# A change to a kernel

A Trainium2 kernel in Tile. Each change is traced through the code before it is run; then its result is given, and at the end why.

## The inputs

From the reference program:

~~~python
D_MODEL = 1024
BATCH = 1
SEQ = 512
DEPTH = 2
N_MIXERS = 2
N_A_LAYERS = (DEPTH + 1) // 2
N_B_LAYERS = DEPTH // 2
HG_EXPAND = 128
HG_HEADS = D_MODEL // HG_EXPAND
HG_KDIM = HG_EXPAND
HG_VDIM = D_MODEL // HG_HEADS
HG_CHUNK = 32
ATT_HEAD_DIM = 128
ATT_HEADS = D_MODEL // ATT_HEAD_DIM
DILATED_GROUPS = ((128, 1), (512, 4), (2048, 16))
N_GROUPS = len(DILATED_GROUPS)
ATT_QKV_COLS = N_GROUPS * 3 * ATT_HEADS * ATT_HEAD_DIM
ROPE_THETA = 500000.0
ROPE_DIM = ATT_HEAD_DIM // 4
D_FF = -(-(8 * D_MODEL) // (3 * 256)) * 256
NORM_EPS = 1e-6
kernel_name = 'hybrid_hgrn2_dilated_attn_block'
_drawn_inputs = setup_inputs
def setup_inputs(seed: int = 0) -> dict:
    key = jax.random.key(seed)
    ks = jax.random.split(key, 16)
    D = D_MODEL
    nrm = jax.random.normal
    x = nrm(ks[0], (BATCH, SEQ, D), jnp.float32)
    c = nrm(ks[1], (BATCH, D), jnp.float32)
    offset = jax.random.randint(ks[2], (BATCH, 1), 0, 1024, dtype=jnp.int32)
    positions = offset + jnp.arange(SEQ, dtype=jnp.int32)[None, :]
    ada_w = nrm(ks[3], (DEPTH, D, 6 * D), jnp.float32) * (0.5 * D ** -0.5)
    ada_b = nrm(ks[4], (DEPTH, 6 * D), jnp.float32) * 0.02
    norm_g = 1.0 + 0.05 * nrm(ks[5], (DEPTH, 4, D), jnp.float32)
    hgrn_w_in = nrm(ks[6], (N_A_LAYERS, D, 4 * D), jnp.float32) * D ** -0.5
    hgrn_lower_bounds = 1.0 + 0.5 * nrm(ks[7], (N_A_LAYERS, D), jnp.float32)
    hgrn_norm_g = 1.0 + 0.05 * nrm(ks[8], (N_A_LAYERS, D), jnp.float32)
    hgrn_w_out = nrm(ks[9], (N_A_LAYERS, D, D), jnp.float32) * D ** -0.5
    attn_w_in = nrm(ks[10], (N_B_LAYERS, D, ATT_QKV_COLS), jnp.float32) * D ** -0.5
    attn_w_out = nrm(ks[11], (N_B_LAYERS, D, D), jnp.float32) * D ** -0.5
    ffn_w_in = nrm(ks[12], (DEPTH, D, 2 * D_FF), jnp.float32) * D ** -0.5
    ffn_w_out = nrm(ks[13], (DEPTH, D_FF, D), jnp.float32) * D_FF ** -0.5
    return {'x': x, 'c': c, 'positions': positions, 'ada_w': ada_w, 'ada_b': ada_b,
            'norm_g': norm_g, 'hgrn_w_in': hgrn_w_in, 'hgrn_lower_bounds': hgrn_lower_bounds,
            'hgrn_norm_g': hgrn_norm_g, 'hgrn_w_out': hgrn_w_out, 'attn_w_in': attn_w_in,
            'attn_w_out': attn_w_out, 'ffn_w_in': ffn_w_in, 'ffn_w_out': ffn_w_out}
def setup_inputs(seed=0):
    import zlib
    import numpy as np
    out = dict(_drawn_inputs(seed))
    spreads = {}
    factors = {}
    for name, (base, spread) in spreads.items():
        noise = np.random.default_rng([zlib.crc32(name.encode()), seed]).standard_normal(out[name].shape)
        drawn = base * np.exp(spread * noise) if base else spread * noise
        out[name] = jnp.asarray(drawn.astype(out[name].dtype))
    for name, factor in factors.items():
        out[name] = (out[name] * factor).astype(out[name].dtype)
    return out
~~~

## The kernel

This version passes the check below. Parts that the changes do not touch are left out, as marked.

~~~python
from contextlib import ExitStack
import heapq
import numpy as np
import concourse.bass as bass
import concourse.tile as tile
from concourse import mybir
from concourse.masks import make_identity
F32 = mybir.dt.float32
F32R = mybir.dt.float32r
I32 = mybir.dt.int32
AF = mybir.ActivationFunctionType
OP = mybir.AluOpType
P = 128
S = 512
D = 1024
KT = D // P
NT = S // P
DFF = 2816
NF = DFF // P
# ... lines 20 to 22 left out
ORDERED = {mybir.EngineType.PE, mybir.EngineType.Activation, mybir.EngineType.DVE, mybir.EngineType.Pool}
# ... lines 24 to 31 left out
class Stream:
    def __init__(self, nc, pool, items, raws, parts):
        self.nc, self.pool, self.items, self.raws, self.parts = nc, pool, items, raws, parts
        self.loaded = 0
        self.done = 0
        self.raw = {}
        self.ready = []
        self.wpos = [i for i, it in enumerate(items) if it[0] == "w"]
        self.taken = 0
# ... lines 41 to 45 left out
        t = self.pool.tile([P, 2048], F32, name=f"raw{i}", tag="raw", bufs=self.raws)
# ... lines 47 to 59 left out
        self.raw[i] = t
    def fill(self, most=99):
        real = lambda i: self.items[i][1] is not None
        while self.loaded < len(self.items) and sum(map(real, range(self.done, self.loaded))) + real(self.loaded) <= self.raws:
            if most == 0:
                return
            most -= 1
            self._load(self.loaded)
            self.loaded += 1
# ... lines 69 to 83 left out
    def pieces(self, n, flat=False):
        i = self.done
        t = self.raw.pop(i)
        hi, lo = self.places(i)
        self.ready.append((hi, lo))
        self.done += 1
        rows = 1 if flat else KT
        size = 2048 // rows // n
        cut = lambda a, k: a.rearrange("p (k c) -> p k c", k=rows)[:, :, k * size:(k + 1) * size]
        def pair(k):
            return (lambda: self.nc.scalar.copy(cut(hi, k), cut(t, k)),
                    lambda: self.nc.vector.tensor_sub(cut(lo, k), cut(t, k), cut(hi, k).bitcast(F32)))
        return [pair(k) for k in range(n)]
# ... lines 97 to 101 left out
    def places(self, i, first=0):
# ... lines 103 to 107 left out
    def take(self, ahead=None):
        ahead = self.parts - 1 if ahead is None else ahead
        k = min(self.taken + ahead, len(self.wpos) - 1)
        stop = next((i for i in range(self.done, len(self.items)) if self.items[i][0] in WHOLE), len(self.items))
        self.process_to(min(self.wpos[k] + 1, stop))
        if k == len(self.wpos) - 1:
            self.process_to(stop)
        self.taken += 1
        return self.ready.pop(0)
class Plan:
    LATE = {"PE": 0.55, "DMA": 0.3}
    def __init__(self):
        self.tasks, self.names, self.seq = [], {}, {}
    def add(self, eng, cost, fn=None, r=(), w=(), goal=None, late=None, urgent=False, other=None):
        t = dict(id=len(self.tasks), eng=eng, cost=cost, fn=fn, goal=goal, urgent=urgent, other=other,
                 late=self.LATE.get(eng, 0.08) if late is None else late, deps=set(), outs=[])
        for keys, writes in ((r, False), (w, True)):
            for key in keys:
                base, sub = key[:2], key[2:]
                n = self.names.setdefault(base, {"made": None, "subs": {}})
                if n["made"] is not None:
                    t["deps"].add(n["made"])
                s = n["subs"].setdefault(sub, [None, []])
                if s[0] is not None:
                    t["deps"].add(s[0])
                if writes:
                    t["deps"].update(s[1])
                    n["subs"][sub] = [t["id"], []]
                else:
                    s[1].append(t["id"])
        t["deps"].discard(t["id"])
        self.tasks.append(t)
        return t["id"]
    def place(self, tag, bufs, make):
        k = self.seq[tag] = self.seq.get(tag, -1) + 1
        base = (tag, k % bufs)
        n = self.names.setdefault(base, {"made": None, "subs": {}})
        t = self.add(None, 0.0, None, w=[("order", tag)])
        deps = self.tasks[t]["deps"]
        for last, readers in n["subs"].values():
            deps.update(readers + ([] if last is None else [last]))
        if n["made"] is not None:
            deps.add(n["made"])
        self.names[base] = {"made": t, "subs": {}}
        box = []
        self.tasks[t]["fn"] = lambda e: box.append(make())
        return Place(base, box)
    def run(self):
# ... lines 156 to 164 left out
        left = {t["id"]: len(t["deps"]) for t in ts}
        ready, free, wait, done, now = {}, {}, {}, [], 0.0
        events = []
        def finish(t, at):
            for o in t["outs"]:
                u = ts[o]
                late = 0.0 if u["eng"] == t["eng"] else t["late"]
# ... lines 172 to 176 left out
        def enter(t):
            wait.setdefault(t["eng"], []).append(t["id"])
            if t["other"]:
                wait.setdefault(t["other"][0], []).append(t["id"])
# ... lines 181 to 185 left out
        while events:
            now = heapq.heappop(events)
            moved = True
            while moved:
                moved = False
                for eng in list(wait):
                    able = [i for i in wait[eng] if ready[i] <= now + 1e-9]
# ... lines 193 to 195 left out
                    for i in able:
                        soon = [u for u in wait[eng] if now + 1e-9 < ready[u] < now + ts[i]["cost"] - 0.15 and ts[u]["urgent"]
# ... lines 198 to 203 left out
                    wait[t["eng"]].remove(i)
# ... lines 205 to 228 left out
class Fillers:
    def __init__(self):
        self.at = {}
        self.n = 0
    def add(self, when, fn):
        self.at.setdefault(max(when, self.n), []).append(fn)
    def tick(self):
        for fn in self.at.pop(self.n, []):
            fn()
        self.n += 1
# ... lines 239 to 241 left out
def block_kernel(tc, x, c, positions, ada_w, ada_b, norm_g, hgrn_w_in, lower, hgrn_norm_g, hgrn_w_out,
# ... lines 243 to 249 left out
    with ExitStack() as ctx:
        ctx.enter_context(tc.tile_pool(name="shift", bufs=1, side="right")).tile([P, 16], F32, name="shift_r")
# ... lines 252 to 255 left out
        uid = [0]
        def bank(tag):
            uid[0] += 1
            return psum.tile([P, 512], F32, name=f"ps_{tag}{uid[0]}", tag=tag, bufs={"mm": 4, "a": 2, "b": 2}[tag])
        def fresh(p, shape, tag, bufs=1, dt=F32):
            uid[0] += 1
            return p.tile(shape, dt, name=f"{tag}{uid[0]}", tag=tag, bufs=bufs)
# ... lines 263 to 291 left out
        gates = {}
# ... lines 293 to 353 left out
        def row_fin(l, v, hf):
            def run(raw):
# ... lines 356 to 359 left out
                if by_pe(l, v):
                    b = bank("b")
# ... lines 362 to 373 left out
        def ada_seq(*vecs):
            res, last = [], None
            for l, v in vecs:
                for hf in range(2):
                    res.append([ada_item(l, v, hf, 0)])
                    res.append(([fin_item(*last)] if last else []) + [ada_item(l, v, hf, 1)])
                    last = (l, v, hf)
            return res + [[], [fin_item(*last)]]
# ... lines 382 to 389 left out
        def weave(ws, others, first, every=1):
            res, o, n = [], list(others), 0
            for i, w in enumerate(ws):
                res.append(w)
                while i >= first + n * every and o:
                    res += o.pop(0)
                    n += 1
            return res + [i for g in o for i in g]
        items = []
        W = hgrn_w_in[0]
        hg = []
        for p in range(4):
            hg += [win(W, D + p * 256), win(W, p * 256)]
            if p:
                hg.append(win(W, 3 * D + (p - 1) * 256))
        hg.append(win(W, 3 * D + 3 * 256))
        hg_o = [wtok(hgrn_w_out[0], kq, hf * 512) for hf in range(2) for kq in range(2)]
        PLAIN = (3, 2)
        def ffn_ws(l):
            a, w = [], ffn_w_in[l]
            for j in range(PLAIN[l]):
                a += [win(w, j * 256), win(w, DFF + j * 256)]
            for f in range(2 * PLAIN[l], NF):
# ... lines 413 to 423 stand in the diff
        AW = attn_w_in[0]
        def av(g, hf):
            return [wtok(AW, kq, (g * 3 + 2) * D + hf * 512) for kq in range(2)]
        by_seven = lambda g: g > 0
        def aqk(g, hd):
            w = [AW[:, (g * 3 + k) * D + hd * P:(g * 3 + k) * D + (hd + 1) * P].rearrange("(k p) n -> p k n", p=P) for k in range(2)]
            return ("quarters", (w[1], w[0])) if by_seven(g) else ("w", tuple(w))
        order, at = [], []
        def values(hf, gs):
            for g in gs:
                order.append(("v", g, hf))
                at.extend([("half", w[1]) for w in av(g, hf)])
        def pairs(hd, gs=range(3)):
            for g in gs:
                order.append(("qk", g, hd))
                at.append(aqk(g, hd))
        def woven(others, every):
            items.extend(weave(at, others, 0, every))
            at.clear()
        for hf in range(2):
            at += av(0, hf)
        pairs(0, (0, 1))
        values(0, (1, 2))
        woven([], 1)
        late = ada_seq((1, 2), (1, 3))
# ... lines 449 to 451 left out
        woven(late[:6], 2)
        values(1, (1, 2))
# ... lines 454 to 456 left out
        woven(late[6:], 2)
        items += [wtok(attn_w_out[0], kq, hf * 512) for hf in range(2) for kq in range(2)]
        f1a, f1b = ffn_ws(1)
        items += f1a + weave(f1b[:9], ada_seq((1, 5)), 0) + f1b[9:]
        st = Stream(nc, wp, items, 2, 3)
        fl = Fillers()
        uh = base.tile([P, KT, S], F32R, name="uh")
        ul = base.tile([P, KT, S], F32R, name="ul")
        def split(hi, lo, src):
            act.copy(hi, src)
            dve.tensor_sub(lo, src, hi.bitcast(F32))
        def three(ps, ah, al, bh, bl, start, stop, part=False):
            pe.matmul(ps, ah, bh, start=start, stop=False, skip_group_check=part)
            pe.matmul(ps, ah, bl, start=False, stop=False, skip_group_check=part)
            pe.matmul(ps, al, bh, start=False, stop=stop, skip_group_check=part)
        def block(whi, wlo, c0, width, ps=None, tok=slice(0, S), kts=range(KT), u=(uh, ul)):
            ps = bank("mm") if ps is None else ps
            for kt in kts:
                a = kt * width + c0
                three(ps[:, tok], whi[:, a:a + P], wlo[:, a:a + P], u[0][:, kt, tok], u[1][:, kt, tok], kt == 0, kt == KT - 1)
# ... lines 477 to 483 left out
        class Turn:
# ... lines 485 to 499 left out
            def gated(self, t, k):
                self.yg[t, k] = fresh(self.pl, [P, 512], "yg", 6)
                dve.tensor_mul(self.yg[t, k], self.y[k][t], self.gate[:, k * 512:(k + 1) * 512])
# ... lines 503 to 525 left out
            def flip(self, t, banks):
                self.b[t] = banks
                for kt in range(KT):
# ... lines 529 to 538 left out
                        act.activation(u[:, k], src, AF.Identity, bias=B, scale=A)
                    else:
                        dve.tensor_scalar(u[:, k], src, A, B, op0=OP.mult, op1=OP.add)
            def hi_of(self, t, q):
                act.copy(uh[:, q * 4:q * 4 + 4, t * P:(t + 1) * P], self.u[t, q])
            def lo_of(self, t, q, sub):
                q4, tok = slice(q * 4, q * 4 + 4), slice(t * P, (t + 1) * P)
                sub.tensor_sub(ul[:, q4, tok], self.u[t, q], uh[:, q4, tok].bitcast(F32))
            def parts_of(self, t, q, sub=pool):
                self.hi_of(t, q)
# ... lines 549 to 571 stand in the diff
                three(y, oh[kt][:, tok], ol[kt][:, tok], w[0][:, c], w[1][:, c], kt == 0, kt == KT - 1)
            def mm(t, kts):
                if t not in y1:
# ... lines 575 to 622 stand in the diff
            n.sq_y(1, 0)
            n.gated(1, 0)
            n.sq_y(2, 0)
            n.upds(0)
            n.sq_y(3, 0)
            n.gated(2, 0)
            n.r_h(0)
            hi_a()
            n.xn(0)
            mm(1, range(8))
# ... lines 633 to 639 left out
            mm(2, range(4))
            n.flip(0, [bank("b"), bank("b")])
# ... lines 642 to 648 left out
            st.fill()
            mm(3, range(4))
            (hi_a, lo_a), (hi_b, lo_b) = st.pieces(2)
            mm(2, range(4, 6))
            n.flip(1, [bank("b"), bank("b")])
# ... lines 654 to 656 left out
            mm(2, range(6, 8))
# ... lines 658 to 666 left out
            mm(3, range(4, 8))
# ... lines 668 to 703 left out
            tok = slice(256, S)
# ... lines 705 to 742 left out
        def token_sums(th, tl, room, uh=uh, ul=ul):
# ... lines 744 to 751 left out
            def cut():
                for k in (3, 0, 2, 1):
                    act.copy(th[:, k], t[k])
                    dve.tensor_sub(tl[:, k], t[k], th[:, k].bitcast(F32))
            return cut
        def seven_products(fs, mid, seeded, spare, th, tl):
# ... lines 758 to 763 left out
            def shift():
# ... lines 765 to 872 left out
        def ffn(l, first, close, nxt, side):
            turns.close()
            close()
            with ExitStack() as fx:
# ... lines 877 to 880 left out
                with ExitStack() as qx:
# ... lines 882 to 887 left out
                    for j in range(PLAIN[l]):
# ... lines 889 to 898 left out
                        if j == 0:
                            cut = token_sums(th, tl, midt[:, NF - 8:])
# ... lines 901 to 907 left out
                roll = fx.enter_context(tc.tile_pool(name=f"roll{l}", bufs=1, side=bass.opposite_side(side)))
                y0 = [bank("mm") for _ in range(NT)]
                y1 = [bank("a"), bank("b"), bank("a"), bank("b")]
                parts = {}
                def part(f):
                    oh, ol = fresh(roll, [P, S], "oh", 5, F32R), fresh(roll, [P, S], "ol", 5, F32R)
# ... lines 914 to 918 left out
                def prods(t, f, w, k, halves=(0, 1)):
                    oh, ol = parts[f]
                    tok = slice(t * P, (t + 1) * P)
                    for n in halves:
                        a = slice(k * D + n * 512, k * D + (n + 1) * 512)
                        three((y0, y1)[n][t], oh[:, tok], ol[:, tok], w[0][:, a], w[1][:, a], f == 0, f == NF - 1)
                for j in range(NJ - 2):
                    if j == 2 and l == 0:
                        with tc.tile_pool(name="angles", bufs=1, side=bass.opposite_side(side)) as rp:
# ... lines 928 to 934 left out
                ws = [st.take(), st.take(1)]
# ... lines 936 to 939 left out
                def mm(t, ks=range(4)):
                    for k in ks:
                        prods(t, NF - 4 + k, ws[k // 2], k % 2)
# ... lines 943 to 1032 left out
        vp = hx.enter_context(tc.tile_pool(name="h_v", bufs=1))
        v_tok = vp.tile([P, NT, D], F32, name="v_tok")
        first, vraw, vhi, vlo = {}, {}, {}, {}
# ... lines 1036 to 1112 left out
        def u_hi(e, tok=slice(0, S)):
            act.activation(uh[:, e, tok], xnT[:, e, tok], AF.Identity, bias=cols[:, 0, e:e + 1], scale=cols[:, 1, e:e + 1])
        def u_lo(e, sub, tok=slice(0, S)):
# ... lines 1116 to 1129 left out
        def v_pass(e, which, hf, t):
            tok = slice(t * P, (t + 1) * P)
# ... lines 1132 to 1144 left out
        early, late = slice(0, 256), slice(256, S)
# ... lines 1146 to 1149 left out
        with tc.manual_schedule(engines=ORDERED):
# ... lines 1151 to 1274 left out
        otp = hx.enter_context(tc.tile_pool(name="h_ot", bufs=1))
        oT = heads_of(otp)
        cx = hx.enter_context(ExitStack())
# ... lines 1278 to 1285 left out
        def tok_proj(done):
            ws = [st.take(), st.take(1)]
            for t in range(NT):
                ps = bank("mm")
                tok = slice(t * P, (t + 1) * P)
# ... lines 1291 to 1388 left out
        def core_d(g):
            hd = g["hd"]
            tb = bank("a")
            for b in range(NT):
                pe.transpose(tb[:, b * P:(b + 1) * P], g["on"][:, b * P:(b + 1) * P], ident)
            act.activation(oT[hd], tb, AF.Copy, scale=hng[:, hd:hd + 1])
        def gate_pair(p):
            whi, wlo = st.take()
            for k in range(2):
                ps = block(whi, wlo, k * P, 256)
                sg = fresh(qp, [P, S], "Q", 2)
                act.activation(sg, ps, AF.Sigmoid)
                dve.tensor_mul(sg, sg, ps)
                fl.add(fl.n + (2 if p < 3 else 4),
                       lambda hd=2 * p + k, sg=sg: dve.tensor_mul(oT[hd], oT[hd], sg))
                fl.tick()
# ... lines 1405 to 1408 left out
        for p in range(4):
            tiles = []
            whi, wlo = st.take()
            for k in range(2):
                ps = block(whi, wlo, k * P, 256)
                T = fresh(sb, [P, S], "T", 3)
                K = fresh(sc, [P, S], "K", 2)
                act.activation(T, ps, AF.Sigmoid)
                act.activation(K, ps, AF.Sigmoid, scale=-1.0)
                tiles.append([T, K])
                fl.tick()
            whi, wlo = st.take()
            for k in range(2):
                ps = block(whi, wlo, k * P, 256)
                Q = fresh(qp, [P, S], "Q", 2)
                act.activation(Q, ps, AF.Sigmoid)
                dve.tensor_mul(Q, Q, ps)
                tiles[k].append(Q)
                if k == 1:
                    for i in range(2):
                        n = fl.n + i
                        g = {}
                        fl.add(n, lambda g=g, a=(2 * p + i, *tiles[i]): g.update(head_prep(*a)))
                        fl.add(n + LAG, lambda g=g: core_a(g))
                        fl.add(n + LAG + 1, lambda g=g: core_b(g))
                        fl.add(n + LAG + 2, lambda g=g: core_c(g))
                        fl.add(n + LAG + 3, lambda g=g: core_d(g))
                fl.tick()
            if p:
                gate_pair(p - 1)
# ... lines 1439 to 1445 stand in the diff
        scr = dpool.tile([NH, 2, S, 2], F32, name="scr")
        h_away = dpool.tile([NT, P, D], F32, name="h_away")
        back = lambda t: lambda: act.dma_start(h[:, t], h_away[t])
        heads = {}
        def open_attention():
            ctx.enter_context(hx)
            otp = hx.enter_context(tc.tile_pool(name="a_ot", bufs=1))
            oT.extend(heads_of(otp))
            store.append(otp)
            hx.enter_context(cx)
            vp = cx.enter_context(tc.tile_pool(name="a_v", bufs=1))
            V.extend(vp.tile([P, NT, 512], F32, name=f"V{g}") for g in range(3))
            banks = {}
            def v_prod(ws, t, kts):
                if t not in banks:
                    banks[t] = bank("mm")
                tok = slice(t * P, (t + 1) * P)
                for kt in kts:
                    w = slice((kt % 4) * 512, (kt % 4 + 1) * 512)
                    three(banks[t], uh[:, kt, tok], ul[:, kt, tok], ws[kt // 4][0][:, w], ws[kt // 4][1][:, w],
                          kt == 0, kt == KT - 1)
                if kts[-1] == KT - 1:
                    act.copy(V[0][:, t], banks[t])
            return v_prod
        ffn(0, first, h0.close, ((1, 0), open_attention), "right")
# ... lines 1471 to 1477 left out
        ap = cx.enter_context(tc.tile_pool(name="a_core", bufs=1))
        mkx = cx.enter_context(ExitStack())
        mk = mkx.enter_context(tc.tile_pool(name="a_short", bufs=1))
        maskN = mk.tile([P, 256], F32, name="maskN")
        maskR = mk.tile([P, 256], F32, name="maskR")
        upx = cx.enter_context(ExitStack())
        up = upx.enter_context(tc.tile_pool(name="a_u", bufs=1))
        up.tile([P, 96], F32, name="pad")
        apart = [up.tile([P, KT, S], F32R, name=f"apart{k}") for k in range(2)]
        for kt in range(KT):
# ... lines 1488 to 1495 left out
        for m in (maskN, maskR):
            sl = slice(P, 256) if m is maskN else slice(0, P)
# ... lines 1498 to 1530 left out
        def scores(hd, g):
# ... lines 1532 to 1542 left out
            if g == 0:
                PN, sN, nN = st_["PN"], st_["sN"], st_["nN"]
# ... lines 1545 to 1562 left out
            else:
                PR, mR = st_["PR"], st_["mR"]
# ... lines 1565 to 1597 left out
        def merge_r(hd):
            st_ = heads[hd]
            wR = weights_of(st_["sR"], st_["oR"])
            for r in range(NT):
                dve.tensor_scalar(st_["PR"][:, r], st_["PR"][:, r], wR[:, r:r + 1], None, op0=OP.mult)
        def merge_n(hd):
            st_ = heads[hd]
            wN = weights_of(st_["sN"], st_["oN"])
            for t in range(NT):
                lo = 0 if t else P
                dve.tensor_scalar(st_["PN"][:, t, lo:256], st_["PN"][:, t, lo:256], wN[:, t:t + 1], None, op0=OP.mult)
        def flip(src, ts, half):
# ... lines 1610 to 1613 left out
            pt = h[:, 3, flip_no[0] % 2 * 512:flip_no[0] % 2 * 512 + 512]
# ... lines 1615 to 1620 left out
        def flips_r(hd):
            st_ = heads[hd]
            st_["p1"] = flip(st_["PR"], range(4), 0)
            st_["p2"] = flip(st_["PR"], range(4), 1)
        def flips_n(hd):
            st_ = heads[hd]
            st_["p0"] = flip(st_["PN"], range(1, 4), 0)
            st_["pn"] = flip(st_["PN"], range(4), 1)
        def pv_r(hd):
            st_ = heads[hd]
            hs = slice((hd % 4) * P, (hd % 4 + 1) * P)
            b = bank("b")
            for r in range(NT):
                sl = slice(r * P, (r + 1) * P)
                pe.matmul(b[:, sl], V[1][:, r, hs], st_["p1"][:, sl], start=True, stop=False)
                pe.matmul(b[:, sl], V[2][:, r, hs], st_["p2"][:, sl], start=False, stop=True)
            act.copy(L4(oT[hd]), V4(b))
        def pv_n(hd):
            st_ = heads.pop(hd)
            hs = slice((hd % 4) * P, (hd % 4 + 1) * P)
            b = bank("b")
            for t in range(NT):
                sl = slice(t * P, (t + 1) * P)
                pe.matmul(b[:, sl], V[0][:, t, hs], st_["pn"][:, sl], start=True, stop=t == 0)
                if t:
                    pe.matmul(b[:, sl], V[0][:, t - 1, hs], st_["p0"][:, sl], start=False, stop=True)
            dve.tensor_add(oT[hd], oT[hd], b)
        plan = Plan()
        ticks, clock = Fillers(), [0.0]
        at_item, places_of = [st.done], {}
        ready_first = list(range(len(st.ready)))
# ... lines 1652 to 1656 left out
        mm_of = lambda tag="mm": plan.place(tag, 4 if tag == "mm" else 2, lambda: bank(tag))
        slot = lambda tag, bufs, shape, pl: plan.place(tag, bufs, lambda: fresh(pl, shape, tag, bufs))
        def PE(cost, fn, r=(), w=()):
            plan.add("PE", cost, lambda e: fn(), r, w, goal=clock[0])
            clock[0] += cost
        def ACT(cost, fn, r=(), w=(), **k):
            plan.add("ACT", cost, lambda e: fn(), r, w, **k)
        def DVE(cost, fn, r=(), w=(), **k):
            plan.add("DVE", cost, lambda e: fn(), r, w, **k)
        def POOL(cost, fn, r=(), w=(), **k):
            plan.add("POOL", cost, lambda e: fn(), r, w, **k)
        def COPY(fn, r=(), w=()):
            plan.add("SP", 0.1, lambda e: fn(), r, w, late=2.4)
        def load_next():
            def make():
                while st.items[st.loaded][1] is None:
                    st.raw[st.loaded] = None
                    st.loaded += 1
                st._load(st.loaded)
                st.loaded += 1
                return st.raw[st.loaded - 1]
            p = plan.place("raw", 2, make)
            plan.add("DMA", 3.4, None, w=[p()], late=2.2)
            queue.append(p)
        queue = []
        for i in range(st.done, st.loaded):
            if st.items[i][1] is not None:
# ... lines 1684 to 1690 stand in the diff
                raw = queue.pop(0)
                if kq[0] == 0:
                    acc_of[l, v, hf] = plan.place("acc", 2, acc_place)
                a = acc_of[l, v, hf]
                for k in range(4):
                    def chunk(k=k):
                        r, sc = V4(raw.t)[:, k], cond[:, kq[0] * 4 + k:kq[0] * 4 + k + 1]
                        if kq[0] * 4 + k == 0:
                            dve.tensor_scalar(a.t, r, sc, None, op0=OP.mult)
                        else:
                            dve.scalar_tensor_tensor(a.t, r, sc, a.t, op0=OP.mult, op1=OP.add)
                    DVE(0.68, chunk, [raw()], [a()])
                if kq[0] == 1:
                    POOL(3.3, lambda: pool.partition_all_reduce(a.t, a.t, P, bass.bass_isa.ReduceOp.add), w=[a()])
                done_with_raw()
                return
            a = acc_of.pop((l, v, hf))
            if kind == "do":
                col = ("col", (l, v, hf))
                for k in range(4):
                    c = l * 4 + v - (1 if v > 2 else 0)
                    DVE(0.36, lambda k=k: to_col(cols[:, c, hf * 4 + k:hf * 4 + k + 1], a.t, k), [a()], [col + (k,)])
                DVE(0.3, lambda: col_done(l, v, slice(hf * 4, hf * 4 + 4)), [col + (k,) for k in range(4)])
                return
            raw = queue.pop(0)
            if hf == 0:
                gates[l, v] = plan.place("gate", 1, lambda: fresh(base, [P, D], "gate", 1))
            place = gates[l, v]
            half_of = lambda: place.t[:, hf * 512:(hf + 1) * 512]
            DVE(0.65, lambda: dve.tensor_add(half_of(), a.t, raw.t[:, 0:512]), [a(), raw()], [place(hf)])
            DVE(0.7, lambda: dve.scalar_tensor_tensor(half_of(), half_of(), 1.0, raw.t[:, 512:D], op0=OP.add, op1=OP.mult),
                [raw()], [place(hf)])
            done_with_raw()
        def next_weights():
            while True:
                item = st.items[at_item[0]]
                at_item[0] += 1
                if item[0] in ("w", "quarters", "half"):
                    return queue.pop(0)
                condition(item)
        def split_place(first):
            return plan.place("hl", 3, lambda: st.part_tiles(first))
        def products(cost, dst, key, terms, begin, reads):
            def go():
# ... lines 1735 to 1740 stand in the diff
        t_of = lambda i: [[a[:, i, k] for a in (th, tl)] for k in range(4)]
        t1, T3, T4, t2 = (t_of(i) for i in range(4))
        def turned(g, rows, q, k, last=False):
            rot = slot("rot", 1, [P, 256], mk)
            DVE(0.37, lambda: dve.stream_shuffle(rot.t, rows.t, [(i + 16) % 32 for i in range(32)]), [rows(i) for i in range(4)], [rot()])
            DVE(0.36, lambda: dve.tensor_mul(rot.t, rot.t, cs[:, 1]), w=[rot()])
            DVE(0.36, lambda: dve.tensor_mul(rows.t, rows.t, cs[:, 0]), w=[rows(i) for i in range(4)])
            DVE(0.36, lambda: dve.tensor_add(rows.t, rows.t, rot.t), [rot()], [rows(i) for i in range(4)])
            if g and not last:
# ... lines 1750 to 1764 left out
        def new_rows():
# ... lines 1766 to 1769 left out
            return plan.place("rows", 2, make)
        def sevens(g, hd):
            s_ = {}
            def cut(part, k):
                raw, p = s_["raw"], s_["p1"]
                ACT(0.58, lambda: act.copy(Q(p.t[0], part), Q(raw.t, k)), [raw(k)], [p("h", part)])
                DVE(0.62, lambda: dve.tensor_sub(Q(p.t[1], part), Q(raw.t, k), Q(p.t[0], part).bitcast(F32)), [raw(k), p("h", part)], [p("l", part)])
            def add(to, k):
                raw = s_["raw"]
                DVE(0.62, lambda: dve.tensor_add(Q(raw.t, to), Q(raw.t, to), Q(raw.t, k)), [raw(k)], [raw(to)])
            def prepare_1():
                s_["raw"] = r = next_weights()
                plan.add(None, 0.0, None, [r()], [r(k) for k in range(4)])
                s_["p1"] = split_place(R0)
                cut(0, 1)
                add(1, 0)
                cut(1, 1)
                add(0, 2)
                add(1, 2)
                cut(2, 1)
                add(1, 3)
            def prepare_2():
                raw = s_["raw"]
                s_["p2"] = p = split_place(R0)
                for n in (1, 0):
                    two = slice(n * 1024, n * 1024 + 1024)
                    keys = [2 * n, 2 * n + 1]
# ... lines 1797 to 1816 left out
            def products_2():
                first, both, u2, u4 = s_["b"]
# ... lines 1819 to 1826 left out
                def keys(n, src, b):
# ... lines 1828 to 1841 left out
        def plain(g, hd):
            s_ = {}
            def prepare():
# ... lines 1845 to 1850 left out
                for n in range(2):
                    two = slice(n * 1024, n * 1024 + 1024)
# ... lines 1853 to 1882 left out
        def value_unit(i, hf):
# ... lines 1884 to 1889 left out
            def cut(tile, o, k, c):
                p, raw = ps[tile], raws[k]
                ACT(1.0, lambda: act.copy(G(p.t[0], o), C(raw.t, c)), [raw(c)], [p("h", o)])
                DVE(1.15, lambda: dve.tensor_sub(G(p.t[1], o), C(raw.t, c), G(p.t[0], o).bitcast(F32)), [raw(c), p("h", o)], [p("l", o)])
            def add(to, one, two):
                (a, ca), (b, cb), (d, cd) = to, one, two
                DVE(1.15, lambda: dve.tensor_add(C(raws[a].t, ca), C(raws[b].t, cb), C(raws[d].t, cd)),
                       [raws[b](cb), raws[d](cd)], [raws[a](ca)])
# ... lines 1898 to 1954 left out
        def scores_of(hd, g):
            st_ = heads[hd]
            q, k = st_.pop(("q", g)), st_.pop(("k", g))
            qk = [q(0), q(1), k(0), k(1)]
            if g == 0:
                PN, pn = PNs[hd % 2], ("PN", hd % 2)
                st_["PN"] = PN
                sN, nN = st_["sN"], st_["nN"] = slot("sN", 2, [P, NT, 2], ap), slot("nN", 2, [P, NT], ap)
                for t2 in range(2):
                    b = mm_of("a")
                    def go(t2=t2, b=b):
                        for t in (2 * t2, 2 * t2 + 1):
                            o, f = (t % 2) * 256, 0 if t else P
                            pe.matmul(b.t[:, o + f:o + 256], q.t[:, t * P:(t + 1) * P], k.t[:, (t - 1) * P + f:(t + 1) * P],
                                      start=True, stop=True)
# ... lines 1970 to 1986 left out
            PR, mR, sR, nR = st_["PR"], st_["mR"], st_["sR"], st_["nR"]
            b = mm_of("a")
            def go():
                for r in range(NT):
                    sl = slice(r * P, (r + 1) * P)
                    pe.matmul(b.t[:, sl], q.t[:, sl], k.t[:, sl], start=True, stop=True)
# ... lines 1993 to 2023 left out
        def merged(hd):
# ... lines 2025 to 2031 left out
            for t in range(NT):
                o = 0 if t else P
                ACT(0.42, lambda t=t, o=o: act.activation(st_["PN"][:, t, o:256], st_["PN"][:, t, o:256], AF.Copy, scale=f.t[:, 0, t:t + 1]),
                    [f(0)], [("PN", hd % 2, t)])
        def flipped(hd, name, which, ts, hf):
            st_ = heads[hd]
            src = st_[which]
            b = mm_of("a")
            reads = [("PR", 0, hf + 1, t) for t in ts] if which == "PR" else [("PN", hd % 2, t) for t in ts]
            def go():
                for t in ts:
                    pe.transpose(b.t[:, t * P:(t + 1) * P], src[:, t, hf * P:(hf + 1) * P], ident)
            PE(0.114 * len(ts), go, reads, [b()])
# ... lines 2045 to 2047 left out
            pt = plan.place("pt", 2, make)
            o = ts[0] * P
            ACT(0.6, lambda: act.copy(pt.t[:, o:], b.t[:, o:]), [b()], [pt()])
            st_[name] = pt
        whole_v = lambda g: [("V", g, n) for n in "XYZU"]
        def sums_r(hd):
            st_ = heads[hd]
            hs = slice((hd % 4) * P, (hd % 4 + 1) * P)
            b, p1, p2 = mm_of("b"), st_["p1"], st_["p2"]
            def go():
                for r in range(NT):
                    sl = slice(r * P, (r + 1) * P)
                    pe.matmul(b.t[:, sl], V[1][:, r, hs], p1.t[:, sl], start=True, stop=False)
                    pe.matmul(b.t[:, sl], V[2][:, r, hs], p2.t[:, sl], start=False, stop=True)
            PE(1.8, go, [p1(), p2()] + whole_v(1) + whole_v(2), [b()])
            ACT(1.05, lambda: act.copy(L4(oT[hd]), V4(b.t)), [b()], [("oT", hd)])
        def sums_n(hd):
            st_ = heads[hd]
            hs = slice((hd % 4) * P, (hd % 4 + 1) * P)
            b, p0, pn = mm_of("b"), st_["p0"], st_["pn"]
            def go():
                for t in range(NT):
                    sl = slice(t * P, (t + 1) * P)
                    pe.matmul(b.t[:, sl], V[0][:, t, hs], pn.t[:, sl], start=True, stop=t == 0)
                    if t:
                        pe.matmul(b.t[:, sl], V[0][:, t - 1, hs], p0.t[:, sl], start=False, stop=True)
            PE(1.6, go, [p0(), pn(), ("V", 0)], [b()])
            DVE(0.63, lambda: dve.tensor_add(oT[hd], oT[hd], b.t), [b()], [("oT", hd)])
            if hd == 3:
                plan.add("SP", 0.1, lambda e: act.dma_start(V[0], v_away), [], [("V", 0)], late=6.0)
        def begin_head(i):
            heads[i] = {}
            n = ticks.n
            ticks.add(n + 3, lambda: scores_of(i, 0))
            ticks.add(n + 5, lambda: scores_of(i, 1))
            ticks.add(n + 7, lambda: scores_of(i, 2))
            ticks.add(n + 9, lambda: merged(i))
            ticks.add(n + 10, lambda: [flipped(i, f"p{k + 1}", "PR", range(4), k) for k in range(2)])
# ... lines 2086 to 2092 stand in the diff
            else:
                two = sevens(g, i) if by_seven(g) else plain(g, i)
                steps += [("qk", g, i, k, *p) for k, p in enumerate(two)]
        ahead = 0
        for n, (kind, g, hd, k, prepare, go) in enumerate(steps):
            while ahead < min(len(steps), n + 3):
                steps[ahead][4]()
                ahead += 1
            if kind == "qk" and g == 0:
                begin_head(hd)
            if kind == "v" and (n == 0 or steps[n - 1][0] != "v"):
                for fn in ticks.at.pop(ticks.n, []):
                    fn()
# ... lines 2106 to 2136 stand in the diff
TC_ARGS = dict(schedule_with_timeline_sim=True)
_OUTS = [((1, S, D), 'float32')]
def _inv_freq():
    f = (500000.0 ** (-np.arange(0, 32, 2, dtype=np.float64) / 32)).astype(np.float32)
    return np.tile(f, 8).reshape(P, 1)
def kernel(**inputs):
    import concourse.bacc as bacc
    from concourse.bass_utils import run_bass_kernel_spmd
    nc = bacc.Bacc("TRN2", target_bir_lowering=False, num_devices=1, dynamic_dma_scratch_size=2048)
# ... lines 2146 to 2150 left out
    for name, a in arrays.items():
        args.append(nc.dram_tensor(name, a.shape, mybir.dt.from_np(a.dtype), kind="ExternalInput").ap())
    for i, (shape, dtype) in enumerate(_OUTS):
        args.append(nc.dram_tensor(f"out_{i}_dram", shape, mybir.dt.from_np(np.dtype(dtype)), kind="ExternalOutput").ap())
# ... lines 2155 to 2158 left out
~~~

## The check

Each version is built for the chip and then run in the instruction-level simulator with its race detector on. The run must end, and the outputs must be finite and agree with the reference within bounds. A version can fail by a data race, a semaphore race, a deadlock, NaN or inf, wrong values, a read of memory that it has not written, or a refusal by the build. The simulator fills memory that was never written with NaN and refuses most reads of bytes that still belong to an earlier tile. Tile gives a tile its slot at its first write; tiles of one tag take their slots in the order in which the code first writes them, while other ready work may be reordered; a deadlock over slots is found when the kernel is built.

## Change 1, to the kernel above

~~~diff
--- before.py
+++ after.py
@@ -413,11 +413,12 @@
                 a.append(("quarters", tuple(w[:, c:c + P].rearrange("(k p) n -> p k n", p=P) for c in (DFF + f * P, f * P))))
             return a, [wrow(ffn_w_out[l], j) for j in range(NF // 2)]
         gate_loads, gate_fins = ada_halves(0, 5)
-        items += weave(hg, ada_seq((0, 2), (0, 4), (0, 3)), 1)
-        items += weave(hg_o, [g for g in ada_seq((1, 4)) if g], 0, 0.5)
+        shift = ada_seq((1, 4))
+        items += weave(hg, ada_seq((0, 2), (0, 4), (0, 3)), 1) + shift[0]
+        items += weave(hg_o, shift[1:4], 0)
         f0a, f0b = ffn_ws(0)
         n0 = 2 * PLAIN[0]
-        items += weave(f0a[:n0], gate_loads[:2] + [gate_fins[:1]], 2) + f0a[n0:]
+        items += weave(f0a[:n0], shift[5:] + gate_loads[:2] + [gate_fins[:1]], 2) + f0a[n0:]
         gate = gate_loads[2:]
         rest = ada_seq((1, 1), (1, 0))
         items += weave(f0b, gate + [gate_fins[1:] + rest[0]] + rest[1:], 0, 0.8)
@@ -549,23 +550,21 @@
                 self.lo_of(t, q, sub)
         def heads_of(otp):
             return [fresh(otp, [P, S], *(("oT", 7) if hd < 6 else ("oT_late", 2))) for hd in range(NH)]
-        def mixer_out(oT, otp, groups, gate, l, side, close, tail=None):
-            aux = ExitStack()
-            oh, ol = [], []
-            def parts(n):
-                uid[0] += 1
-                pp = aux.enter_context(tc.tile_pool(name=f"parts{uid[0]}", bufs=1, side=bass.opposite_side(side)))
-                place = not oh
-                for _ in range(n):
-                    oh.append(fresh(pp, [P, S], f"oh{len(oh)}", 1, F32R))
-                if place:
-                    pp.tile([P, 72], F32, name=f"pad{uid[0]}")
-            def cut(kt):
-                ol.append(fresh(otp, [P, S], *(("oT", 7) if kt < 7 else ("oT_late", 2)), F32R))
-                split(oh[kt], ol[kt], oT[kt])
-            parts(groups[0])
-            y0 = [bank("mm") for _ in range(NT)]
-            y1 = {}
+        def out_parts(aux, oh, n, side):
+            uid[0] += 1
+            pp = aux.enter_context(tc.tile_pool(name=f"parts{uid[0]}", bufs=1, side=bass.opposite_side(side)))
+            place = not oh
+            for _ in range(n):
+                oh.append(fresh(pp, [P, S], f"oh{len(oh)}", 1, F32R))
+            if place:
+                pp.tile([P, 72], F32, name=f"pad{uid[0]}")
+        low_place = lambda otp, kt: fresh(otp, [P, S], *(("oT", 7) if kt < 7 else ("oT_late", 2)), F32R)
+        def mixer_out(oT, otp, gate, l, side, close, made=None):
+            if made is None:
+                aux, oh, ol, y0, y1 = ExitStack(), [], [], [bank("mm") for _ in range(NT)], {}
+                out_parts(aux, oh, KT, side)
+            else:
+                aux, oh, ol, y0, y1, ws = made
             def prods(y, t, kt, w):
                 tok = slice(t * P, (t + 1) * P)
                 c = slice((kt % 4) * 512, (kt % 4 + 1) * 512)
@@ -575,48 +574,22 @@
                     y1[t] = bank("a")
                 for kt in kts:
                     prods(y1[t], t, kt, ws[kt // 4])
-            if tail is None:
+            if made is None:
                 for kt in range(KT):
                     if kt % 4 == 0:
                         w = st.take()
-                    cut(kt)
+                    ol.append(low_place(otp, kt))
+                    split(oh[kt], ol[kt], oT[kt])
                     for t in range(NT):
                         prods(y0[t], t, kt, w)
                 ws = [st.take(1), st.take(0)]
-            else:
-                with tc.manual_schedule(engines=ORDERED):
-                    for kt in range(3):
-                        cut(kt)
-                    for kt in range(KT):
-                        if kt % 4 == 0:
-                            w = st.take(0)
-                        if kt == KT - 1:
-                            ws = [st.take(0), st.take(0)]
-                            mm(0, range(7))
-                        for t in range(NT):
-                            prods(y0[t], t, kt, w)
-                        if kt == 0:
-                            for fn in tail[-1]:
-                                fn()
-                            parts(groups[1])
-                        if kt < 4:
-                            cut(kt + 3)
-                        for fn in tail.get(kt, ()):
-                            fn()
-                        if kt == 6:
-                            cut(7)
-                        if kt in (4, 5):
-                            for hi_f, lo_f in st.pieces(2, True):
-                                hi_f()
-                                lo_f()
-                            st.fill()
             close()
             n = Turn(side, y0, y1, gate, (l, 1))
             fixed.enter_context(tc.manual_schedule(engines=ORDERED))
             (hi_a, lo_a), (hi_b, lo_b) = st.pieces(2)
             n.sq_y(0, 0)
             n.gated(0, 0)
-            mm(0, range(8) if tail is None else (7,))
+            mm(0, range(8) if made is None else (7,))
             n.sq_y(0, 1)
             n.gated(0, 1)
             n.r_y(0)
@@ -1439,7 +1412,7 @@
         gate_pair(3)
         cx.close()
         tcx.close()
-        first = mixer_out(oT, otp, (8,), gates.pop((0, 2)), 0, "left", lambda: None)
+        first = mixer_out(oT, otp, gates.pop((0, 2)), 0, "left", lambda: None)
         h0 = hx
         hx, cx = ExitStack(), ExitStack()
         oT, V, store = [], [], []
@@ -1684,7 +1657,7 @@
                 queue.append(plan.place("raw", 2, lambda i=i: st.raw[i]))
         def done_with_raw():
             load_next()
-        acc_of = {}
+        acc_of, of_units = {}, []
         def condition(item):
             kind, src, _, (l, v, hf, *kq) = item
             if kind == "ada":
@@ -1735,6 +1708,7 @@
                 todo = [p for t in terms() for p in t]
                 for i, (x, y) in enumerate(todo):
                     pe.matmul(dst(), x, y, start=begin and i == 0, stop=i == len(todo) - 1, skip_group_check=True)
+            of_units.append(len(plan.tasks))
             PE(cost, go, reads, [key])
         triple = lambda xh, xl, yh, yl: ((xh, yh), (xh, yl), (xl, yh))
         a_of = lambda r, c: [[a[:, r * 4 + k, c * 256:c * 256 + 256] for a in apart] for k in range(4)]
@@ -2086,7 +2060,7 @@
             ticks.add(n + 11, lambda: sums_r(i))
             ticks.add(n + 11, lambda: [flipped(i, "p0", "PN", range(1, 4), 0), flipped(i, "pn", "PN", range(4), 1)])
             ticks.add(n + 12, lambda: sums_n(i))
-        steps, after = [], []
+        steps = []
         for kind, g, i in order:
             if kind == "v":
                 steps += [("v", None, None, k, *p) for k, p in enumerate(value_unit(g - 1, i))]
@@ -2106,31 +2080,70 @@
             go()
             if kind == "qk" and by_seven(g):
                 ticks.tick()
-        for _ in range(2):
+        aux, oh, ol, y1 = ExitStack(), [], [], {}
+        rows_of, ws, opened = [], [], ("opened", 0)
+        def out_weights():
             raw, p = next_weights(), plan.place("hl", 3, lambda: st.part_tiles(0))
             for n in range(2):
                 two = slice(n * 1024, n * 1024 + 1024)
-                ACT(1.0, lambda raw=raw, p=p, two=two: act.copy(p.t[0][:, two], raw.t[:, two]), [raw()], [p("h", n)], goal=clock[0])
-                DVE(1.15, lambda raw=raw, p=p, two=two: dve.tensor_sub(p.t[1][:, two], raw.t[:, two], p.t[0][:, two].bitcast(F32)),
-                    [raw(), p("h", n)], [p("l", n)], goal=clock[0])
+                ACT(1.0, lambda: act.copy(p.t[0][:, two], raw.t[:, two]), [raw()], [p("h", n)])
+                DVE(1.15, lambda: dve.tensor_sub(p.t[1][:, two], raw.t[:, two], p.t[0][:, two].bitcast(F32)), [raw(), p("h", n)], [p("l", n)])
             done_with_raw()
-            after.append(p)
+            ws.append(p)
+        def open_parts(n, after, close):
+            t = plan.add(None, 0.0, lambda e: (close(), out_parts(aux, oh, n, "left")), [], [opened + (len(rows_of),)])
+            plan.tasks[t]["deps"].update(after)
+            rows_of.extend([opened + (len(rows_of),)] * n)
+        def out_cut(kt):
+            ACT(0.58, lambda: act.copy(oh[kt], oT[kt]), [("oT", kt), rows_of[kt]], [("oh", kt)])
+            def low():
+                ol.append(low_place(store[0], kt))
+                dve.tensor_sub(ol[kt], oT[kt], oh[kt].bitcast(F32))
+            ours.add(len(plan.tasks))
+            DVE(0.62, low, [("oT", kt), ("oh", kt)], [("ol", kt), ("lows", 0)])
+        def out_prods(b, t, kt, w):
+            tok, c = slice(t * P, (t + 1) * P), slice((kt % 4) * 512, (kt % 4 + 1) * 512)
+            def go():
+                three(b.t, oh[kt][:, tok], ol[kt][:, tok], w.t[0][:, c], w.t[1][:, c], kt == 0, kt == KT - 1)
+            PE(0.68, go, [("oh", kt), ("ol", kt)] + [w(a, kt % 4 // 2) for a in "hl"], [b()])
+        def come_back(t, keys):
+            plan.add("ACT", 0.1, lambda e: back(t)(), [], keys, late=6.0)
+        ours = set()
+        out_weights()
+        out_weights()
+        open_parts(3, of_units, upx.close)
+        for kt in range(3):
+            out_cut(kt)
+        y0 = [mm_of() for _ in range(NT)]
+        last = ticks.n
+        for kt in range(KT):
+            if kt == 7:
+                y1[0] = mm_of("a")
+                for k in range(7):
+                    out_prods(y1[0], 0, k, ws[2 + k // 4])
+            for t in range(NT):
+                out_prods(y0[t], t, kt, ws[kt // 4])
+            for _ in range({0: 3, 2: 1, 4: 1, 5: 1, 6: 1}.get(kt, 0)):
+                ticks.tick()
+            if kt == 0:
+                open_parts(5, [t["id"] for t in plan.tasks if t["eng"] == "PE" or t["eng"] == "DVE" and t["id"] not in ours], mkx.close)
+                come_back(0, [("PN", 0, t) for t in range(NT)])
+            if kt < 4:
+                out_cut(kt + 3)
+            if kt == 5:
+                come_back(2, [("PR", 0, g, r) for g in (1, 2) for r in range(NT)])
+                come_back(1, [("PN", 1, t) for t in range(NT)])
+            if kt == 6:
+                assert not ticks.at
+                come_back(3, [plan.place("pt", 2, lambda: None)() for _ in range(2)])
+                out_cut(7)
+            if kt in (4, 5):
+                out_weights()
         with tc.manual_schedule(engines=ORDERED | {mybir.EngineType.SP}):
             planned = plan.run()
-        st.ready += [tuple(p.t) for p in after]
-        st.done, st.taken = at_item[0], st.taken + sum(k == "qk" and not by_seven(g) for k, g, _ in order)
-        for st_ in heads.values():
-            for name, p in st_.items():
-                if isinstance(p, Place):
-                    st_[name] = p.t
-        for name, p in gates.items():
-            if isinstance(p, Place):
-                gates[name] = p.t
-        upx.close()
-        tail = {-1: [lambda: pv_n(6), lambda: scores(7, 2), mkx.close], 2: [lambda: merge_r(7), back(0)], 3: [lambda: merge_n(7)],
-                4: [lambda: flips_r(7)], 5: [lambda: pv_r(7), lambda: flips_n(7), back(2)], 6: [lambda: pv_n(7), back(1)],
-                7: [back(3)]}
-        first = mixer_out(oT, store[0], (3, 5), gates.pop((1, 2)), 1, "left", cx.close, tail)
+        st.done, st.taken = at_item[0], st.taken + 4 + sum(k == "qk" and not by_seven(g) for k, g, _ in order)
+        made = aux, oh, ol, [b.t for b in y0], {0: y1[0].t}, [p.t for p in ws[2:]]
+        first = mixer_out(oT, store[0], gates.pop((1, 2)).t, 1, "left", cx.close, made)
         ffn(1, first, hx.close, None, "right")
 _INS = ['x', 'c', 'positions', 'ada_w', 'ada_b', 'norm_g', 'hgrn_w_in', 'hgrn_lower_bounds', 'hgrn_norm_g',
         'hgrn_w_out', 'attn_w_in', 'attn_w_out', 'ffn_w_in', 'ffn_w_out']
~~~

### Trace

1. The hunks in order.
   - Item order: `shift = ada_seq((1, 4))` is spread over the `hg`, `hg_o` and `f0a` lists. This touches the load sequence and tag "raw".
   - `mixer_out`: `parts` and `cut` become `out_parts` and `low_place`. `tail` becomes `made`, and the manual tail schedule goes. Tags "oT", "oT_late", "oh0".."oh7"; banks "mm" and "a".
   - First `mixer_out` call: its `groups` argument is gone; all eight `oh` still come from one pool.
   - `of_units` collects the task ids made in `products`.
   - `after` is removed.
   - The end of attention: out weights, pool closes, cuts, out products and the returns of `h` become Plan tasks. Tags "hl" (3), "raw" (2), "pt" (2), "mm" (4), "a" (2). `st.done`, `st.taken` and the gate are handed over.

2. Item order. `ada_seq((1, 4))` runs hf 0 and 1 and returns six groups: load, load, load, [fin, load], [], [fin]. `shift[0]` follows `hg`. `shift[1:4]` goes after `hg_o` items 0, 1 and 2, because `first` is 0 and `every` is 1. `shift[5:]` goes after `f0a[2]`. Only index 4 is dropped, and it is empty. Could `st.pieces`, which pops `items[self.done]`, meet a fin item? After the fourth `hg_o` weight, `done` points at `f0a[0]`, and two more w items follow before the fin. The printed Turn code calls `pieces` twice there. Before the change an ada load stood in the same third position, so the distance is kept.

3. Pool tags of the low parts. "oT" has 7 slots: `oT0`..`oT5` fill 0..5, `ol0` fills 6, `ol1` takes the slot of `oT0`, and `ol6` that of `oT5`. "oT_late" has 2: `oT6`, `oT7`, then `ol7` in the slot of `oT6`. `low` tasks are chained by writing `("lows", 0)`, so `ol.append` runs in kt order and `ol[kt]` indexes correctly. Each `oT[k-1]` is last read by its own copy and subtract, both emitted before `ol[k]`. No slot cycle appears.

4. Does each cut enter the plan after the last write to its `oT`? Dependencies follow the order of `add`, so a cut added early would read a partial sum. The removed tail started with `pv_n(6)` and `scores(7, 2)`, with `merge_r(7)` later, so at the loop's end the counter N equals n6+12, with scores(7,1) at n7+5 already run. With N = n7+6, the remaining events are `sums_n(6)` at N, `scores_of(7, 2)` at N+1, `merged` at N+3, PR flips at N+4, `sums_r(7)` and the PN flips at N+5, and `sums_n(7)` at N+6. The new ticks are 3 after kt 0, then one each after kt 2, 4, 5 and 6: seven in all. `out_cut(6)` is added at kt 3, after `sums_n(6)`; `out_cut(7)` at kt 6, after `sums_n(7)`. `assert not ticks.at` holds on this count.

5. Returns of `h`. `come_back(0)` writes the keys `("PN", 0, t)`, whose last readers, the flips of head 6, were added earlier. `come_back(2)` writes `("PR", 0, 1..2, r)`, after the PR flips of kt 4. `come_back(1)` follows the PN flips of kt 5. `come_back(3)` waits on two new "pt" places, which collect the reads of `sums_n(7)`. Each dependency points at a task already added.

6. Pool closes. `open_parts(3, of_units, upx.close)` waits for every `products` task, the printed users of `apart`. The removed code also ran `scores(7, 2)` after `upx.close()`, so that head's q and k do not live in that pool. `mkx.close` waits for all PE tasks and all DVE tasks but the cuts. Masks and `rot` are used by then. Any ACT or Pool user of `a_short` is in left-out lines.

7. Weight stream. "hl" has 3 places. The third `out_weights` (kt 4) displaces an attention place, and the fourth (kt 5) displaces `ws[0]`, whose last readers at kt 3 are already added. `ws[1]` serves kt 4..7, while `ws[2]` and `ws[3]` go to `mixer_out`. Each `done_with_raw` loads one further item, so `f1a[0]` and `f1a[1]` are loaded when `st.done = at_item[0]`. `st.taken` gains the 4 that four `take(0)` calls once added.

8. Who writes the bytes of `ws[0]`? In `out_weights`:
   `two = slice(n * 1024, n * 1024 + 1024)`
   `ACT(1.0, lambda: act.copy(p.t[0][:, two], raw.t[:, two]), [raw()], [p("h", n)])`
   and the DVE line likewise. The removed lines read `lambda raw=raw, p=p, two=two:`. The new lambdas take no defaults. Are they called at once? `ACT` is `plan.add("ACT", cost, lambda e: fn(), r, w, **k)`, which only stores the function; `plan.run()` calls it at the end. `two` is a local of `out_weights`, one cell shared by all four lambdas. `raw` and `p` do not change within a call, so those bindings are sound. `two` does change: n = 0 gives 0:1024, n = 1 gives 1024:2048, and the cell keeps the latter.

9. By hand at run time, for the first call. The task keyed `p("h", 0)` copies `raw[:, 1024:2048]` into `hi[:, 1024:2048]`. The task keyed `p("h", 1)` does the same again. Both subtracts write `lo[:, 1024:2048]`. Columns 0:1024 of hi and lo are written by neither. The keys were evaluated eagerly with n = 0 and n = 1, so the plan believes both halves are ready. Elsewhere the passing code binds explicitly where a loop variable is deferred, as in `def chunk(k=k)`.

10. The reader. `out_prods(y0[0], 0, 0, ws[0])` uses `c = slice(0, 512)` and calls `three` with `w.t[0][:, c]` and `w.t[1][:, c]`. kt 1 reads 512:1024. Both lie in the unwritten half, and kt 4 and 5 do the same with `ws[1]`, as do kt 0, 1, 4 and 5 of the second output half with `ws[2]` and `ws[3]`. Does anything else fill them? `p` comes from `plan.place("hl", 3, lambda: st.part_tiles(0))`, made anew for each call, and no other task holds `p`. The body of `part_tiles` is left out. As a fresh tile of a rotating tag, its slot still holds the bytes of an earlier weight tile. Were it a view of a lasting tile, stale attention weights would enter the product and the values would be wrong.

11. The remaining places. In `out_prods`, `open_parts`, `out_cut` and `come_back` the deferred names are parameters, fixed per call. `mm(0, (7,))` ends the group begun by kt 0..6 in `y1[0]`, with `start` at kt 0 and `stop` at kt 7. The Trainium skill's PSUM page states that a matmul without the first flag adds where the written bit is set, so that accumulation continues. The copies and subtracts are SBUF operations on ACT and DVE, legal there.

12. Weighing. The late-bound `two` is certain on every schedule: half of each out-projection weight tile goes unwritten, and the kt 0 matmul of the attention mixer output is its first reader. The hidden pool users of step 6 are only possible. The forecast is a read of a tile's bytes that were never written and belong to an earlier tile, with wrong values as the alternative if `part_tiles` returns lasting storage.

Verdict before the run: it reads memory that it has not written, or goes out of bounds (chance of passing: 3 in 100).

### Result

The version read memory that it had not written, or went out of bounds.

~~~text
RuntimeError: Attempt to read data for sbuf tensor hiq59_10845 (id: 1008) accessed memory that's potentially conflicting with
  - hiq44_9585 (line 103, 
~~~

## Trying a fix

Steps 8 to 10 found this. The read tensor is hiq59_10845, id 1008, likely an out-projection high part; hiq44_9585 is the slot's earlier tile, and the message is cut after its line 103. Each deferred lambda needs its own `two`; binding there keeps both plan keys true.

~~~diff
--- before.py
+++ after.py
@@ -2087,6 +2087,6 @@
             for n in range(2):
                 two = slice(n * 1024, n * 1024 + 1024)
-                ACT(1.0, lambda: act.copy(p.t[0][:, two], raw.t[:, two]), [raw()], [p("h", n)])
-                DVE(1.15, lambda: dve.tensor_sub(p.t[1][:, two], raw.t[:, two], p.t[0][:, two].bitcast(F32)), [raw(), p("h", n)], [p("l", n)])
+                ACT(1.0, lambda two=two: act.copy(p.t[0][:, two], raw.t[:, two]), [raw()], [p("h", n)])
+                DVE(1.15, lambda two=two: dve.tensor_sub(p.t[1][:, two], raw.t[:, two], p.t[0][:, two].bitcast(F32)), [raw(), p("h", n)], [p("l", n)])
             done_with_raw()
             ws.append(p)
~~~

Each copy and subtract now keeps the slice of its own n, so the tasks keyed 0 and 1 write columns 0:1024 and 1024:2048 of both parts before `out_prods` reads them. No tile, task or dependency is added. The remaining risk is a fault this read hid: an early close of `a_short` or `a_u`, or a return into `h` ahead of a left-out reader. The build and the run up to this read make that less likely. Chance of passing: 85 in 100.

The patched version passed the check.

The pass confirms that binding `two` in both lambdas was enough; the two bindings were tried together, and the patched version was not run on a chip. The patch cures the fault: both column halves are now written, with no task or dependency added. It gives up no part of the change, and the printed code shows no other place to mend. Calling `hiq44_9585` the slot's earlier tile rests on the left-out `part_tiles`; the message itself says "potentially conflicting".

## Why change 1 failed

The rule is Python's: a deferred closure sees the value that a captured variable has when the closure runs, here the last one of the loop, while a dependency key built at the call keeps the value of that moment. Before the change, the defaults in `lambda raw=raw, p=p, two=two:` protected these lines. On a chip, by the code, half of each projection weight would be stale bytes and the product wrong; not run.

The trace in hindsight. Step 8 decided it, by setting `two` against the stored lambda; steps 9 and 10 carried it to the reader, and the claims that decide hold. In step 10, "no other task holds `p`" is true of writers only: `ws.append(p)` hands it to the `out_prods` tasks, which read it. Step 11 calls the deferred names parameters, but `tok` and `c` in `out_prods` are locals; each is assigned once per call, so they are safe all the same. Step 10 left the body of `part_tiles` open; the message favours its first reading, a slot with an earlier tile's bytes. Step 4's start N = n6+12 = n7+6 was inferred from the removed tail, as some lines that might tick are left out; the patched version passed with `assert not ticks.at` in place, so by then no event was left over. Step 6 left ACT or Pool users of `a_short` open; the patched version keeps that close and passed, which settles it for the simulator only. No second fault showed.

To carry over. When instructions move into a deferred plan, list the variables each stored function captures and check which are reassigned, by a loop or by any later statement, before it runs; dependency keys evaluated eagerly will not reveal the difference.
